# A change to a kernel

A Trainium2 kernel in raw Bass. Each change is traced through the code before it is run; then its result is given, and at the end why.

## The inputs

From the reference program:

~~~python
D_MODEL = 1024
BATCH = 1
SEQ = 1024
DEPTH = 2
DEC_BATCH = 8
DEC_SEQ = 4
PAST_LEN = 2048
PAGE_SIZE = 128
HEAD_DIM = 64
A_HEADS = 4
A_KV_HEADS = 2
IDX_HEADS = 4
IDX_DIM = 64
TOPK_MAX = 256
Q_BLOCK = 128
B_HEADS = 4
B_DK = 64
B_DV = 64
C_HEADS = 4
C_PATTERNS = ((128, 1), (512, 4), (2048, 16))
C_MAX_WINDOW = 2048
D_HEADS = 4
RET_DECAY_BASE = 5.0
ROPE_BASE = 10000.0
LIN_CHUNK = 64
N_BUCKETS = 32
MAX_DISTANCE = 2048
D_FF = -(-8 * D_MODEL // (3 * 256)) * 256
EPS = 1e-6
NEG_BIG = -1e30
F_FLOOR = 1e-30
D_IN = sum(w for _, w in IN_SPLITS)
MIX_WIDTH = (A_HEADS + C_HEADS + D_HEADS) * HEAD_DIM + B_HEADS * B_DV
kernel_name = 'hymba_style_dsa_hgrn2_dilated_retention_step'
F32 = jnp.float32
_drawn_inputs = setup_inputs
def setup_inputs(seed: int = 0) -> dict:
    key = jax.random.key(seed)
    ks = jax.random.split(key, 20)
    n_pages = PAST_LEN // PAGE_SIZE
    n_used = DEC_BATCH * n_pages
    n_pool = n_used + (n_used + 3) // 4
    c_buf = min(C_MAX_WINDOW, PAST_LEN)
    nrm = lambda k, shape, s: s * jax.random.normal(k, shape, F32)
    page_table = jax.random.permutation(ks[7], n_pool)[:n_used].reshape(DEC_BATCH, n_pages).astype(jnp.int32)
    return {
        'x_prompt': nrm(ks[0], (BATCH, SEQ, D_MODEL), 1.0),
        'x_sample': nrm(ks[1], (DEC_BATCH, DEC_SEQ, D_MODEL), 1.0),
        'cache_a_kv': nrm(ks[2], (DEPTH, n_pool, PAGE_SIZE, 2, A_KV_HEADS, HEAD_DIM), 1.0),
        'cache_a_kidx': nrm(ks[3], (DEPTH, n_pool, PAGE_SIZE, IDX_DIM), 1.0),
        'cache_c_kv': nrm(ks[4], (DEPTH, DEC_BATCH, c_buf, 2, C_HEADS, HEAD_DIM), 1.0),
        'state_hgrn': nrm(ks[5], (DEPTH, DEC_BATCH, B_HEADS, B_DK, B_DV), 1.0),
        'state_ret': nrm(ks[6], (DEPTH, DEC_BATCH, D_HEADS, HEAD_DIM, HEAD_DIM), 1.0),
        'page_table': page_table,
        'norm_mix': 1.0 + nrm(ks[8], (DEPTH, D_MODEL), 0.05),
        'w_in': nrm(ks[9], (DEPTH, D_MODEL, D_IN), D_MODEL ** -0.5),
        'hgrn_lb_logits': nrm(ks[10], (DEPTH, B_HEADS * B_DK), 1.0),
        'hgrn_norm': 1.0 + nrm(ks[11], (DEPTH, B_DV), 0.05),
        'rel_bias': nrm(ks[12], (N_BUCKETS, A_HEADS + C_HEADS), 0.1),
        'w_out': nrm(ks[13], (DEPTH, MIX_WIDTH, D_MODEL), MIX_WIDTH ** -0.5),
        'norm_ffn': 1.0 + nrm(ks[14], (DEPTH, D_MODEL), 0.05),
        'w_gate': nrm(ks[15], (DEPTH, D_MODEL, D_FF), D_MODEL ** -0.5),
        'w_up': nrm(ks[16], (DEPTH, D_MODEL, D_FF), D_MODEL ** -0.5),
        'w_down': nrm(ks[17], (DEPTH, D_FF, D_MODEL), D_FF ** -0.5),
        'norm_final': 1.0 + nrm(ks[18], (D_MODEL,), 0.05),
    }
def setup_inputs(seed=0):
    import zlib
    import numpy as np
    out = dict(_drawn_inputs(seed))
    spreads = {}
    factors = {'rel_bias': 4.374}
    for name, (base, spread) in spreads.items():
        noise = np.random.default_rng([zlib.crc32(name.encode()), seed]).standard_normal(out[name].shape)
        drawn = base * np.exp(spread * noise) if base else spread * noise
        out[name] = jnp.asarray(drawn.astype(out[name].dtype))
    for name, factor in factors.items():
        out[name] = (out[name] * factor).astype(out[name].dtype)
    return out
~~~

## The kernel

This version passes the check below. Parts that the changes do not touch are left out, as marked.

~~~python
from contextlib import ExitStack
import math
import numpy as np
import concourse.bass as bass
from concourse import mybir
F32 = mybir.dt.float32
F32R = mybir.dt.float32r
BF16 = mybir.dt.bfloat16
U32 = mybir.dt.uint32
I32 = mybir.dt.int32
ALU = mybir.AluOpType
ACT = mybir.ActivationFunctionType
AX = mybir.AxisListType.X
P = 128
D = 1024
DEPTH = 2
SEQ = 1024
NB, NT = 8, 4
NS = NB * NT
TT = SEQ + NS
# ... lines 21 to 25 left out
H = 4
FF = 2816
FR = FF // P
TOPK = 256
EPS = 1e-6
NEG = -1e30
F_FLOOR = 1e-30
SW = PAST + NS
CK = 896
CW_KEYS = CK + NS
SLOT = 8 * 132
NSLOT = 4
J_A, J_B, J_CV, J_C, J_D, J_OUT, J_GU = 0, 7, 15, 17, 21, 29, 37
PART = 6
NPART, LASTR = FR // PART, FR % PART
PJ = 2 * PART + KR
NJOBS = J_GU + NPART * PJ + 2 * LASTR + KR
_c = [0]
def _take(n):
    _c[0] += n
    return _c[0] - n
C_ONES, C_BD = _take(P), _take(P)
C_LM = _take(8 * P)
C_ID = C_LM
C_QD, C_KD = _take(2 * P), _take(2 * P)
C_QDS, C_KDS = _take(2 * NT), _take(2 * NT)
C_EBD = _take(2 * 16)
C_REP = _take(P)
C_TOK = _take(NS)
C_TRI = _take(P)
C_SEQM = _take(NS)
C_NM = _take(NB)
C_BITF = _take(32)
NCONST = _c[0]
DECAYS = H * (P + NS)
LINE = 2180
XO, MIX, AQ, AV, BI, CR, CV, SC, SS, QZA, WORK = (
    0, 8448, 16896, 20064, 21252, 23556, 27780, 30084, 35332, 34308, 37412)
SQ, ACC, VAR = (33664, 8448), (35776, 10560), (33664, 11616)
BR, WKEY, IQ, RELU, IQZ, IOWN, FLAGS = 0, 6336, 8448, 11616, 13664, 14176, 11616
IKB = [CR, CR + 2048, CR + 4096, BR]
NIK = len(IKB)
HALF = PAST // 2
KB = [WKEY, MIX, 14848]
SP, SPT = 10560, 12672
LOG = [10560, SC]
PTB = [14656, SC + 4096]
OSB = [QZA, SC + 6144]
BIAS = [[WKEY, SS], [0, 2048]]
# ... lines 75 to 90 stand in the diff
MIXD = MIX + 6 * TT
HNH, HDH = 8448, 16896
HDL = HDH + PART * TT
WH = HDL + PART * TT
SIL = WH + NSLOT * 1024
HT = SIL + 3 * CW
INIT, LSUM, LDIL, LOWN = 14000, QZA, SC, SC + 4 * 384
SCO = [0, 384, 896, 1536, 2304, 3200]
def build(nc, xT, wjobs, gains, consts, bits_u, ropet, decays, onehot, linemask, relb, lblog, ptab,
          ikT, kT_pool, v_pool, ckT, cv, sh, sr,
          yT, akT, aikT, avP, avS, ckTo, cvP, cvS, hgP, hgS, rtP, rtS):
    ctx = ExitStack()
    with ctx:
        def sb(name, shape, dt=F32, stack=ctx):
            return stack.enter_context(nc.sbuf_tensor(name, shape, dt))
        with ExitStack() as once:
            Hn = sb("Hn", [P, KR, TT], F32, once)
            WS = sb("WS", [P, NSLOT, SLOT], F32, once)
            U = sb("U", [P, WORK], F32, once)
        HnR = sb("HnR", [P, KR, TT], F32R)
        WSR = sb("WSR", [P, NSLOT, SLOT], F32R)
        sb("U_0", [P, HNH])
        HNHR = sb("HNHR", [P, KR, TT], F32R)
        HDHR = sb("HDHR", [P, PART * TT], F32R)
        HDLR = sb("HDLR", [P, PART * TT], F32R)
        WHR = sb("WHR", [P, NSLOT, 1024], F32R)
        sb("U_1", [P, WORK - SIL])
        X = U[:, XO:XO + KR * TT].rearrange("p (r t) -> p r t", t=TT)
        CT = sb("CT", [P, NCONST])
        BITU = sb("BITU", [P, 32], U32)
        GN = sb("GN", [P, 2 * KR * DEPTH + KR + DEPTH])
        LBL = sb("LBL", [P, 2, DEPTH])
        LBS = sb("LBS", [P, DEPTH, 2])
        sm = sb("sm", [P, 160])
        smu = sb("smu", [P, 32], U32)
        dgt = sb("dgt", [P, 2, P])
        idb = sb("idb", [P, P], BF16)
        PT = sb("PT", [1, NB * NPAGE], I32)
        PS = ctx.enter_context(nc.psum_tensor("PS", [P, 8, 512], F32))
        PSF = PS[:, :, :].rearrange("p b n -> p (b n)")
        Hnf = Hn[:, :, :].rearrange("p r t -> p (r t)")
        HLOG = Hnf[:, HL:HL + CW_KEYS]
        bline = nc.dram_tensor("bline", (8, LINE), F32, kind="Internal").ap()
        btile = nc.dram_tensor("btile", (8, P, SEQ), F32, kind="Internal").ap()
        bsamp = nc.dram_tensor("bsamp", (8, NT, SW), F32, kind="Internal").ap()
        xres = nc.dram_tensor("xres", (P, KR, TT), F32, kind="Internal").ap()
        dtok = nc.dram_tensor("dtok", (P, 6, TT), F32, kind="Internal").ap()
        dval = nc.dram_tensor("dval", (P, 2, 9 * P), F32, kind="Internal").ap()
        bdil = nc.dram_tensor("bdil", (H, NT, CW_KEYS), F32, kind="Internal").ap()
# ... lines 140 to 142 left out
        iq_in = {n: ctx.enter_context(nc.semaphore(f"iq_in{n}")) for n in range(4, NB)}
# ... lines 144 to 164 left out
        pj_ps, pj_ev = sem("pj_ps"), sem("pj_ev")
        pd_ps, pd_ev, pd_in, pd_rot, pd_val, pd_gate = (
            sem(f"pd_{q}") for q in ("ps", "ev", "in", "rot", "val", "gate"))
        pd_st = [sem(f"pd_st{i}") for i in range(3)]
        out_dma, x_out, x_in = sem("out_dma"), sem("x_out"), sem("x_in")
        sc_ps, sc_relu, sc_acc = sem("sc_ps"), sem("sc_relu"), sem("sc_acc")
        iqz0, iqz = sem("iqz0"), sem("iqz")
        ik_in = [sem(f"ik_in{i}") for i in range(4)]
        ss_ps, ss_relu, ss_wsel, ss_sum, ss_done = map(sem, ("ss_ps", "ss_relu", "ss_wsel", "ss_sum", "ss_done"))
        bi_in = [sem("bi_in0"), sem("bi_in1")]
        at_qk, at_add, at_exp, at_rc, at_tr, at_pt, at_pv, at_rb, at_mix = map(
            sem, ("at_qk", "at_add", "at_exp", "at_rc", "at_tr", "at_pt", "at_pv", "at_rb", "at_mix"))
        qz0, qz = sem("qz0"), sem("qz")
        kp_in = [sem("kp_in0"), sem("kp_in1"), sem("kp_in2")]
        vp_in = [sem("vp_in0"), sem("vp_in1"), sem("vp_in2")]
        cb_in = [sem(f"cb_in{i}") for i in range(4)]
        as_l1 = sem("as_l1")
        as_k, as_qk, as_max, as_exp, as_dg, as_tr, as_pt, as_v, as_os, as_ot, as_mix = map(
            sem, ("as_k", "as_qk", "as_max", "as_exp", "as_dg", "as_tr", "as_pt", "as_v", "as_os", "as_ot", "as_mix"))
        wo_ps, wo_add, wo_split, mx_split = map(sem, ("wo_ps", "wo_add", "wo_split", "mx_split"))
        tab_in, dec_in, st_in = sem("tab_in"), sem("dec_in"), sem("st_in")
        g_act, g_dec, g_gated = sem("g_act"), sem("g_dec"), sem("g_gated")
        g_qf, g_z, g_att, g_msk, g_msa, g_sat = map(
            sem, ("g_qf", "g_z", "g_att", "g_msk", "g_msa", "g_sat"))
        g_ready, g_tr, g_kn, g_kv, g_s, g_in, g_vb = map(
            sem, ("g_ready", "g_tr", "g_kn", "g_kv", "g_s", "g_in", "g_vb"))
        g_sin, g_skv, g_sst, g_o, g_sq, g_mean, g_cen, g_inv, g_gate, g_mix = map(
            sem, ("g_sin", "g_skv", "g_sst", "g_o", "g_sq", "g_mean", "g_cen", "g_inv", "g_gate", "g_mix"))
        gu_ps, gu_silu, gu_h = sem("gu_ps"), sem("gu_silu"), sem("gu_h")
        w_split, dn_ps, dn_add = sem("w_split"), sem("dn_ps"), sem("dn_add")
        sbias_in = sem("sbias_in")
        def cst(c, n):
            return CT[:, c:c + n]
        ident = cst(C_ID, P)
        def rows(base, n):
            return U[:, base:base + n * TT].rearrange("p (r t) -> p r t", t=TT)
        aq, iq, br, cr = rows(AQ, 3), rows(IQ, 3), rows(BR, 6), rows(CR, 4)
        na = U[:, AV:AV + 9 * 132].rearrange("p (i c) -> p i c", c=132)
        ncv = U[:, CV:CV + 9 * 256].rearrange("p (i c) -> p i c", c=256)
        nbi = U[:, BI:BI + 9 * 256].rearrange("p (i c) -> p i c", c=256)
        dr, zd, gate_d = Hn[:, 0:4, :], Hn[:, 4:8, :], Hn[:, 4:6, :]
        ndv = U[:, NDV:NDV + 2048].rearrange("p (i c) -> p i c", c=256)
        vown = (nbi[0:NS, 8, :], U[0:NS, DOWN:DOWN + 256])
        mixall = rows(MIX, KR)
        mixa, mixb, mixc, mixd = (mixall[:, 2 * m:2 * m + 2, :] for m in range(4))
        kld, qed = Hn[:, 0:2, :], Hn[:, 2:4, :]
        scs = [U[:, SC + SCO[i - 2]:SC + SCO[i - 2] + (i + 1) * P] for i in range(2, TILES)]
        ss = U[0:NS, SS:SS + SW]
        def bc(ap, axis, n):
# ... lines 214 to 219 stand in the diff
        WQ = sm[:, 8:44].rearrange("p (i h) -> p i h", h=4)
        WCOL = sm[:, 44:45]
        CNT, NEED, CGT = sm[:, 45:52], sm[:, 52:59], sm[:, 59:66]
        GMIX, GFFN, HG = sm[:, 66:74], sm[:, 74:82], sm[:, 82:83]
        LB, OML, EPSC = sm[:, 83:85], sm[:, 85:87], sm[:, 90:91]
        SMX, SRS, SRC = sm[:, 87:88], sm[:, 88:89], sm[:, 89:90]
        WSEL = sm[:, 96:128]
        THR, CAND, KEEP, SGN = smu[:, 0:7], smu[:, 7:14], smu[:, 14:21], smu[:, 21:28]
        THRF, CANDF = THR.bitcast(F32), CAND.bitcast(F32)
        NRM = ((nrm_sq, nrm_acc, nrm_sum, nrm_inv, 0), (nrm_sq, nrm_acc, nrm_sum, nrm_inv, 1),
               (first_sq, first_acc, first_sum, first_inv, 0))
        NRM_AT = (0, 1, 1)
        GFIN = GN[:, 2 * KR * DEPTH:2 * KR * DEPTH + KR]
        def slot(j, n):
            return WS[:, j % NSLOT, 0:n]
        def out_hi(m):
            s = m % NSLOT
            return HDHR[:, 4 * TT + s * 1024:4 * TT + (s + 1) * 1024] if s < 2 else HDLR[:, (s - 2) * 1024:(s - 1) * 1024]
        def mix_hi(k):
            return HDLR[:, 2048 + k * TT:2048 + (k + 1) * TT] if k < 4 else HDHR[:, (k - 4) * TT:(k - 3) * TT]
        SLOT_SUM = [16 * ((NJOBS - 1 - i) // NSLOT + 1) for i in range(NSLOT)]
        def loaded(eng, L, j, more=0):
            eng.wait_ge(w_in[j % NSLOT], L * SLOT_SUM[j % NSLOT] + 16 * (j // NSLOT + 1) + more * 16)
        proj = []
        for r in range(3):
            proj.append((J_A + r, "T", iq[:, r, :], 128))
        proj.append((J_A + 3, "N", na, 132))
        for r in range(3):
            proj.append((J_A + 4 + r, "T", aq[:, r, :], 128))
        for r in range(6):
            proj.append((J_B + r, "T", br[:, r, :], 128))
        for r in range(2):
            proj.append((J_B + 6 + r, "N", nbi[:, :, r * P:(r + 1) * P], 128))
        for r in range(2):
            proj.append((J_CV + r, "N", ncv[:, :, r * P:(r + 1) * P], 128))
        for r in range(4):
            proj.append((J_C + r, "T", cr[:, r, :], 128))
        PI, PA, PB, PCV, PC = range(0, 4), range(4, 7), range(7, 15), range(15, 17), range(17, 21)
        PROJ_NO = {q[0]: n for n, q in enumerate(proj)}
        def ffn_place(j):
            p = min((j - J_GU) // PJ, NPART)
            return p, j - J_GU - p * PJ, PART if p < NPART else LASTR
        def job_floats(j):
            if j == J_A + 3:
                return 8 * 132
            if j < J_GU:
                return 1024
            _, i, n = ffn_place(j)
            return 1024 if i < 2 * n else n * P
# ... lines 269 to 285 left out
        def selected(i):
            o = SC + (SCO[i - 3] if i > 2 else 704)
# ... lines 288 to 321 left out
        def _(pool):
# ... lines 323 to 325 left out
            with pool.Fori(0, DEPTH) as L:
# ... lines 327 to 343 left out
                for j in range(NSLOT, NJOBS):
                    if j == NSLOT:
                        for n in range(4, NB):
# ... lines 347 to 369 left out
        def _(sp):
# ... lines 371 to 374 left out
            with sp.Fori(0, DEPTH) as L:
# ... lines 376 to 404 left out
                    pages(sp, L, kT_pool, KB[n], kp_in[n], n)
                sp.wait_ge(pj_ev, 4 * (PA[-1] + 1))
                sp.wait_ge(out_dma, 48)
                store(lay(akT), aq[:, 2, :])
                sp.wait_ge(pj_ev, 4 * (PC[-1] + 1))
                store(lay(ckTo), cr[:, 2:4, :])
                store(lay(cvP), ncv[:, 0:8, :])
                store(lay(cvS), ncv[0:NS, 8, :])
                for n in (4, 6):
                    sp.wait_ge(as_k, n - 2)
                    pages(sp, L, kT_pool, KB[n % 3], kp_in[n % 3], n)
                for n in (2, 1, 4, 6):
                    if n < 3:
                        sp.wait_ge(as_k, (0, 8, 6)[n])
                    else:
                        sp.wait_ge(as_v, n - 2)
                    pages(sp, L, v_pool, KB[n % 3], vp_in[n % 3], n)
                sp.wait_ge(as_v, 7)
                sp.wait_ge(tile_tab, 16)
                bias_tiles(0, 0)
                for i in range(3):
                    sp.wait_ge(pd_st[i], 16 * (STAGED.count(i) + (i > 0)))
                bias_tiles(0, 1)
                def cached(pool_ap, n, dst):
                    sp.dma_start(dst, pool_ap[bass.ds(L * NB + n, 1)].rearrange("a p n -> (a p) n")).then_inc(cb_in[n % 4], 16)
                def held(n):
                    return Hnf[:, HK[n % 4]:HK[n % 4] + 2 * CK]
                sp.wait_ge(pd_ps, 24)
                for n in range(4):
                    cached(ckT, n, held(n))
                sp.wait_ge(ss_done, 3)
                sp.dma_start(U[64:80, DILB:DILB + CW_KEYS], bdil.rearrange("h t s -> (h t) s")).then_inc(sbias_in, 16)
                sp.wait_ge(as_k, NB + 4)
                for n in range(4, NB):
                    cached(ckT, n, held(n))
                sp.wait_ge(at_mix, NU)
                sp.dma_start(U[:, SIN:SIN + 1024], lay(sh)).then_inc(st_in, 16)
                sp.wait_ge(as_k, 2 * NB)
                for n in range(4):
                    cached(cv, n, held(n))
                sp.wait_ge(g_sst, 1)
                store(lay(hgP), U[:, ST + 7 * P:ST + 8 * P])
                store(lay(hgS), U[:, SIN:SIN + 1024])
                bias_tiles(1, 0)
                sp.wait_ge(as_v, NB + 4)
                sp.dma_start(dr, dtok[:, 0:4, :]).then_inc(pd_in, 16)
                sp.dma_start(U[:, COS:COS + TT], ropet[:, 0:TT]).then_inc(tab_in, 16)
                sp.dma_start(U[:, SIN_T:SIN_T + TT], ropet[:, TT:2 * TT]).then_inc(tab_in, 16)
                for o in range(0, P, 64):
# ... lines 454 to 463 stand in the diff
                sp.dma_start(U[:, SIN:SIN + 1024], lay(sr)).then_inc(st_in, 16)
# ... lines 465 to 471 stand in the diff
                                 dval[:, r, 0:8 * P].rearrange("p (i c) -> p i c", c=P)).then_inc(pd_val, 16)
                sp.wait_ge(as_mix, 2)
                sp.dma_start(X[:, 0:4, :], xres[:, 0:4, :]).then_inc(x_in, 16)
                sp.wait_ge(g_sat, 2)
                sp.dma_start(gate_d, dtok[:, 4:6, :]).then_inc(pd_gate, 16)
                sp.wait_ge(g_mix, 1)
                sp.dma_start(X[:, 4:8, :], xres[:, 4:8, :]).then_inc(x_in, 16)
                sp.wait_ge(g_sst, 2)
                store(lay(rtP), U[:, ST + 7 * P:ST + 8 * P])
                store(lay(rtS), U[:, SIN:SIN + 1024])
                sp.wait_ge(out_dma, 176)
                sp.wait_ge(layer_done, 4 * (L + 1))
                sp.sem_inc(scrap, 1)
                sp.sem_clear(range(layer_sems[0].num, layer_sems[-1].num + 1))
                sp.sem_inc(layer_go, 1)
            sp.wait_ge(nrm_done, 6)
            sp.dma_start(yT, Hn[:, :, :]).then_inc(out_dma, 16)
            sp.wait_ge(out_dma, 16)
        @block.tensor
        def _(pe):
            mm = pe.matmul
            pe.wait_ge(init_in, 7 * 16)
            for q in range(5):
                mm(PS[0:8, q, 0:436], U[0:32, INIT + 2 * LINE:INIT + 2 * LINE + 8],
                   U[0:32, INIT + q * 436:INIT + (q + 1) * 436],
                   start=True, stop=True).then_inc(line_ps, 1)
            def norm_sums(which):
                _, acc, done, _, base = NRM[which]
                o = ACC[NRM_AT[which]]
                for c in range(NCH):
                    pe.wait_ge(acc, 9 * base + 6 + c + 1)
                    mm(PS[:, (6 + c) % 8, 0:CW], cst(C_ONES, P), U[:, o + c * CW:o + (c + 1) * CW],
                       start=True, stop=True).then_inc(done, 1)
            def project(L, nos):
                for n in nos:
                    j, kind, _, nc_ = proj[n]
                    loaded(pe, L, j)
                    if n >= 2:
                        pe.wait_ge(pj_ev, 4 * (n - 1))
                    base = (n % 2) * 3
                    w = slot(j, 8 * nc_).rearrange("p (k c) -> p k c", c=nc_)
                    if kind == "T":
                        for c in range(NCH):
                            for k in range(KR):
                                if n == 0 and k % 4 == 0:
                                    pe.wait_ge(nrm_done, 2 * c + k // 4 + 1)
                                i = mm(PS[:, base + c, 0:CW], w[:, k, :], Hn[:, k, c * CW:(c + 1) * CW],
                                       start=k == 0, stop=k == KR - 1)
                    else:
# ... lines 521 to 560 left out
            def attend(k, q_at, k_at, v_at):
# ... lines 562 to 609 left out
                for s in range(NU + 2):
# ... lines 611 to 621 left out
                    if k == 0 and s == NU:
                        pe.wait_ge(at_add, 2 * NU)
                        c_keys(range(4, NB), (0, 1))
# ... lines 625 to 642 left out
            def lane(n):
                g = n % 4
                return slice(32 * g, 32 * g + 32)
            def sample_a(L):
                pe.wait_ge(pj_ev, 4 * (PC[-1] + 1))
                pe.wait_ge(qz, 1)
                def scores(seqs):
# ... lines 650 to 654 left out
                    for b in range(5):
                        for n in seqs:
# ... lines 657 to 659 left out
                            m = mm(PS[lane(n), b, 0:512 if b < 4 else NS], q, k, start=n < 4, stop=False,
# ... lines 661 to 669 left out
                def values(seqs):
# ... lines 671 to 675 left out
                    for j in range(NPAGE):
                        for n in seqs:
                            p = SPT + j * P
                            o = KB[n % 3] + j * P
                            m = mm(PS[lane(n), 1, n // 4 * P:n // 4 * P + P], U[:, p:p + P][:, lane(n)], U[:, o:o + P],
# ... lines 681 to 705 left out
                for n in range(NB):
                    p = SPT + 16 * P
                    mm(PS[lane(n), 1, n // 4 * P:n // 4 * P + P], U[0:NS, p:p + P][:, lane(n)], na[0:NS, 8, 0:P],
# ... lines 709 to 714 left out
                retain(L, 5)
                retain(L, 6)
                values((7,))
                retain(L, 7, (0,))
                pe.wait_ge(as_os, 1)
                for b in range(2):
                    m = pe.transpose(PS[:, 0, b * P:(b + 1) * P], U[:, SP + b * P:SP + (b + 1) * P], ident)
                m.then_inc(as_ot, 1)
                retain(L, 7, (1, 2))
                pe.wait_ge(pd_ev, 3 * 8)
            def c_keys(seqs, banks):
                for n in seqs:
                    pe.wait_ge(cb_in[n % 4], 16 * (n // 4 + 1))
                for hp in range(2):
                    for at, col, w in ((0, 0, 512), (1, 0, 384), (1, 384, NS)):
                        for n in seqs:
                            q = U[:, QZC[hp] + n * 32:QZC[hp] + n * 32 + 32]
                            o = HK[n % 4] + hp * CK + at * 512
                            k = cr[:, 2 + hp, SEQ:TT] if col else Hnf[:, o:o + w]
                            m = mm(PS[lane(n), banks[at], col:col + w], q, k, start=hp == 0 and col == 0,
                                   stop=False, skip_group_check=True)
                            if hp and col:
                                m.then_inc(as_k, 1)
            def c_bias(banks):
                b0, b1 = banks
                mm(PS[:, b1, 384:384 + NS], CT[0:NS, C_REP:C_REP + P], CT[0:NS, C_SEQM:C_SEQM + NS],
                   start=False, stop=False, skip_group_check=True).then_inc(as_qk, 1)
                pe.wait_ge(as_qk, 2)
                pe.wait_ge(sbias_in, 32)
                rep = CT[64:80, C_REP:C_REP + P]
                mm(PS[:, b0, :], rep, U[64:80, DILB:DILB + 512], start=False, stop=True, skip_group_check=True)
                mm(PS[:, b1, 0:384], rep, U[64:80, DILB + 512:DILB + CK], start=False, stop=True, skip_group_check=True)
                mm(PS[:, b1, 384:384 + NS], rep, U[64:80, DILB + CK:DILB + CW_KEYS], start=False, stop=True,
                   skip_group_check=True).then_inc(as_qk, 1)
            def c_turn():
                pe.wait_ge(as_dg, 2)
                for b in range(2):
                    for j in range(4 * b, 4 * b + 4):
                        w = P if j < 7 else NS
                        m = mm(PS[0:w, 4 + b, (j % 4) * P:(j % 4 + 1) * P], HLOG[:, j * P:j * P + w], DG(0),
                               start=True, stop=True)
                    m.then_inc(as_tr, 1)
            def c_values(seqs, bank):
                for n in seqs:
                    mm(PS[lane(n), bank, 0:256], U[0:NS, CPT[7]:CPT[7] + P][:, lane(n)], ncv[0:NS, 8, :],
                       start=True, stop=False, skip_group_check=True)
                for n in seqs:
                    pe.wait_ge(cb_in[n % 4], 16 * (n // 4 + 3))
                for j in range(7):
# ... lines 764 to 770 stand in the diff
            def c_mix():
                pe.wait_ge(as_os, 3)
                for q in range(4):
                    o = OSC[q // 2] + q % 2 * P
                    m = pe.transpose(PS[:, 5, q * P:(q + 1) * P], U[:, o:o + P], ident)
                m.then_inc(as_ot, 1)
            def gla(k, steps):
                base = len(STEPS_B) * k
                nbd = (nbi, ndv)[k]
                kl, qe = (kg, qf) if k == 0 else (kld, qed)
                att = att_units(k)
                def o_at(h, c):
                    a, r = (h % 2) * 64, h // 2
                    return PS[a:a + 64, 2 * r + c // 4, (c % 4) * P:(c % 4 + 1) * P]
                def keys(l, a, r):
                    return zd[a:a + 64, 2 + r, :] if k == 1 else kg[a:a + 64, r, :]
                def quer(l, a, r):
                    return zd[a:a + 64, r, :] if k == 1 else (br if l == 0 else qf)[a:a + 64, r, :]
                def transposes(r):
                    for c in range(TILES):
                        m = pe.transpose(PS[:, 6 + c // 4, (c % 4) * P:(c % 4 + 1) * P], kl[:, r, c * P:(c + 1) * P],
                                         ident)
                    m.then_inc(g_tr, 1)
                def values(r):
                    for c in range(TILES):
                        for a in range(2):
                            h = a + 2 * r
                            m = mm(o_at(h, c), nbd[:, c, h * 64:(h + 1) * 64], att[:, r, a, c, :],
                                   start=c % 4 == 0, stop=False, skip_group_check=True)
                def products(r):
                    for c in range(TILES):
                        for a in range(2):
                            h = a + 2 * r
                            m = mm(PS[a * 64:a * 64 + 64, 5 - r, c * 64:(c + 1) * 64],
                                   klt[:, r, c, a * 64:a * 64 + 64], nbd[:, c, h * 64:(h + 1) * 64],
                                   start=True, stop=True, skip_group_check=True)
                    m.then_inc(g_kv, 1)
                pe.wait_ge(g_ready, k + 1)
                for s, (l, r, half) in enumerate(steps):
                    if s == 2:
                        (c_turn, c_mix)[k]()
                    u = base + s
                    if l == 1:
                        pe.wait_ge(g_qf, 1)
                    elif l >= 2:
                        pe.wait_ge(g_z, 2 * (l - 2) + r + 1)
                    if s >= 3 and s - 3 < NB_DVE:
                        pe.wait_ge(g_msk, NB_DVE * k + s - 2)
                    elif s >= 3:
                        pe.wait_ge(g_msa, s - 3 - NB_DVE + 1)
# ... lines 821 to 870 left out
                for n in range(NB):
# ... lines 872 to 965 left out
            with pe.Fori(0, DEPTH) as L:
# ... lines 967 to 984 left out
                head_mean(0, rows(ZB, 2), (g_sq, 1), g_mean, 1, ((1, 3, 6), (4, 5, 7)))
# ... lines 986 to 993 left out
                c_values(range(4, NB), 4)
# ... lines 995 to 1007 left out
        def _(act):
            def copy(out, in_):
                return act.activation(out, in_, ACT.Copy)
# ... lines 1011 to 1053 left out
            act.dma_start(bdil[:, :, CK:CW_KEYS], own[4:8]).then_inc(line_tab, 16)
# ... lines 1055 to 1057 left out
            act.dma_start(bdil[:, :, 384:CK], bass.AP(line, o + 1536, [[LINE, H], [-1, NT], [1, 512]])
                          ).then_inc(line_tab, 16)
            act.dma_start(btile, bass.AP(line, 1155, [[LINE, 8], [-1, P], [1, SEQ]])).then_inc(tile_tab, 16)
            def project(nos):
                for n in nos:
# ... lines 1063 to 1070 left out
                    else:
                        for b in range(NCH):
                            m = 3 if b < 2 else 2
                            copy(dst[:, 3 * b:3 * b + m, :], PS[:, base + b, 0:m * nc_].rearrange(
                                "p (i c) -> p i c", c=nc_)).then_inc(pj_ev, 1)
                        copy(dst[0:NS, 8, :], PS[0:NS, base + 2, 2 * nc_:3 * nc_]).then_inc(pj_ev, 1)
# ... lines 1077 to 1096 left out
            def spread_iq():
                act.wait_ge(iqz0, 1)
                for h in range(H):
                    a = (h % 2) * 64
                    for g in range(2):
                        copy(diag_rows(IQZ + g * 4 * NT, h)[g * 64:g * 64 + 64, 0:4],
                             sample_cols(iq[:, h // 2, :])[a:a + 64, g * 4:g * 4 + 4])
                for g in range(2):
                    i = copy(U[g * 64:g * 64 + 64, IOWN:IOWN + NS], iq[0:64, 2, SEQ:TT])
# ... lines 1106 to 1120 left out
            def attend(k):
                for s in range(NU + 2):
                    if k == 0 and s == NU // 2:
                        act.wait_ge(as_k, NB + 4)
                        copy(HLOG, PSF[:, 0:CW_KEYS]).then_inc(as_l1, 1)
# ... lines 1126 to 1134 left out
                    if s >= 2:
# ... lines 1136 to 1140 left out
                        copy(U[:, o:o + P], PS[:, 7, 0:P]).then_inc(at_rb, 1)
            def retain(i, chunks=range(NCH)):
                at = STAGE[STAGED[i]]
                for c in chunks:
# ... lines 1145 to 1147 left out
                    if i < 6:
                        copy(U[:, at + c * CW:at + (c + 1) * CW], PS[:, 5 + c, 0:CW]).then_inc(pd_ev, 1)
                    elif c < 2:
                        copy(U[:, at + c * 384:at + (c + 1) * 384], PS[:, 5 + c, 0:384]).then_inc(pd_ev, 1)
                    else:
                        copy(U[:, at + 768:at + 1024], PS[:, 7, 0:256])
                        copy(U[0:NS, at + 1024:at + 1152], PS[0:NS, 7, 256:384]).then_inc(pd_ev, 1)
                if chunks[-1] == NCH - 1:
                    act.wait_ge(pd_ev, 3 * i + 3)
                    if i < 6:
                        act.dma_start(dtok[:, i, :], U[:, at:at + TT]).then_inc(pd_st[STAGED[i]], 16)
                    else:
                        act.dma_start(dval[:, i - 6, 0:1024], U[:, at:at + 1024]).then_inc(pd_st[STAGED[i]], 16)
                        act.dma_start(dval[0:NS, i - 6, 1024:1152], U[0:NS, at + 1024:at + 1152]
                                      ).then_inc(pd_st[STAGED[i]], 16)
            def sample_a():
                act.wait_ge(out_dma, 16 * 7)
                retain(0)
                retain(1)
                act.wait_ge(pd_st[0], 32)
                act.wait_ge(as_max, 1)
                act.activation(U[:, SP:SP + SW], PSF[:, 0:SW] , ACT.Exp, bias=SMX, scale=E ** -0.5,
                               accum_out=SRS).then_inc(as_exp, 1)
                retain(2, (0,))
                for b in range(5):
                    if b == 4:
                        retain(2, (1,))
                    act.wait_ge(as_tr, b + 1)
                    if b == 4:
                        copy(U[0:NS, SPT + 2048:SPT + 2176], PS[0:NS, 0, 0:P]).then_inc(as_pt, 1)
                    else:
                        copy(U[:, SPT + b * 512:SPT + (b + 1) * 512], PS[:, (0, 2, 3, 4)[b], :]).then_inc(as_pt, 1)
                retain(2, (2,))
                act.wait_ge(ss_done, 3)
                for i in range(3, 7):
                    retain(i)
                act.wait_ge(as_v, NB)
                copy(U[:, SP:SP + 256], PS[:, 1, 0:256]).then_inc(as_os, 1)
                retain(7, (0,))
                act.wait_ge(as_ot, 1)
                for h in range(H):
                    r = h // 2
                    i = copy(tokens(mixa[:, h % 2, :])[r * 64:r * 64 + 64],
                             pairs(PS[r * 64:r * 64 + 64, 0, NT * h:NT * h + 1], 144))
                i.then_inc(as_mix, 1)
                retain(7, (1, 2))
            def c_exp():
                act.wait_ge(as_max, 2)
                act.activation(HLOG, HLOG, ACT.Exp, bias=SMX, scale=-E ** -0.5, accum_out=SRS).then_inc(as_exp, 1)
            def c_turn():
                act.wait_ge(as_tr, 6)
# ... lines 1199 to 1205 stand in the diff
                copy(U[:, OSC[half]:OSC[half] + 256], PS[:, (7, 4)[half], 0:256]).then_inc(as_os, 1)
            def c_mix():
                act.wait_ge(as_ot, 2)
                for h in range(H):
                    r, a = h // 2, (h % 2) * 64
                    o = r * P + NT * h
                    i = copy(tokens(mixc[:, r, :])[a:a + 64], pairs(PS[a:a + 64, 5, o:o + 1], 272))
                i.then_inc(as_mix, 1)
            def evict_b():
                att = att_units(0)
                for s in range(NB_DVE, len(STEPS_B)):
                    l, r, _ = STEPS_B[s]
                    w, n = 1 << (l - 1), 1 << (7 - l)
                    act.wait_ge(g_att, s + 1)
                    if s < NB_DVE + 2:
                        act.wait_ge(g_msk, s - 1)
                    prod = PSF[:, 1024 * (s % 3):1024 * (s % 3 + 1)].rearrange("p (g n w) -> p g n w", n=n, w=w)
                    dst = att[:, r].rearrange("p a c t -> p (a c) t")
                    for b in range(n):
                        p = 2 * w * b
                        i = copy(dst[p:p + w, :, p + w:p + 2 * w], prod[p:p + w, :, b, :])
                    i.then_inc(g_msa, 1)
            def states(k):
                for r in range(2):
                    act.wait_ge(g_tr, 3 * k + r + 1)
                    copy(U[:, KT + r * 1024:KT + (r + 1) * 1024], PSF[:, 3072:4096]).then_inc(g_kn, 1)
                act.wait_ge(g_tr, 3 * k + 3)
                copy(U[0:NS, KTS:KTS + 256], PS[0:NS, 7, 0:256]).then_inc(g_kn, 1)
                mix = (mixb, mixd)[k]
                act.wait_ge(g_sin, k + 1)
                for r in range(2):
                    copy(mix[:, r, SEQ:TT], PS[:, 6, r * NS:(r + 1) * NS])
                act.wait_ge(g_in, k + 1)
                for r in range(2):
                    i = copy(mix[:, r, 0:SEQ], PSF[:, 1024 * r:1024 * (r + 1)])
                i.then_inc(g_o, 1)
            def norm_b():
                z1 = rows(ZI, 2)
                act.drain()
                act.activation(rows(ZB, 2), mixb, ACT.Square).then_inc(g_sq, 1)
                act.activation(br[:, 4:6, :], br[:, 4:6, :], ACT.Silu).then_inc(g_gate, 1)
                c_out(0)
                act.activation(sm[:, 159:160], EPSC, ACT.Exp)
                act.wait_ge(g_mean, 1)
                for c, b in enumerate((1, 3, 6)):
                    copy(z1[:, 0, c * CW:(c + 1) * CW], PS[:, b, 0:CW])
                copy(z1[:, 1, 0:2 * CW].rearrange("p (c w) -> p c w", w=CW), PS[:, 4:6, 0:CW])
                copy(z1[:, 1, 2 * CW:TT], PS[:, 7, 0:CW])
            def inverse_b():
                z1 = rows(ZI, 2)
                act.activation(z1, z1, ACT.Ln, bias=EPSC)
                act.drain()
                act.activation(z1, z1, ACT.Exp, scale=-0.5).then_inc(g_inv, 1)
            def finish_d():
                z0, z1 = Hn[:, 0:2, :], Hn[:, 2:4, :]
                act.wait_ge(g_cen, 1)
                act.activation(z0, mixd, ACT.Square).then_inc(g_sq, 1)
                act.wait_ge(pd_gate, 16)
                act.activation(gate_d, gate_d, ACT.Silu).then_inc(g_gate, 1)
                act.wait_ge(g_mean, 3)
                for r in range(2):
                    act.activation(z1[:, r, :].rearrange("p (c w) -> p c w", w=CW), PS[:, 3 * r:3 * r + 3, 0:CW],
                                   ACT.Ln, bias=EPSC)
                act.drain()
                act.activation(z1, z1, ACT.Exp, scale=-0.5).then_inc(g_inv, 1)
            def gates(f, n):
                for t in range(3 * n):
                    act.wait_ge(gu_ps, f * (3 * PART) + t + 1)
                    act.activation(U[:, SIL + (t % 3) * CW:SIL + (t % 3 + 1) * CW], PS[:, 2 * (t % 3), 0:CW],
                                   ACT.Silu).then_inc(gu_silu, 1)
            with act.Fori(0, DEPTH) as L:
                project(PI)
                act.drain()
                spread_iq()
                score()
                act.wait_ge(ss_sum, 1)
                project(PA)
                act.drain()
                spread_q(0)
                project(PB)
                project(PCV)
                project(PC)
                act.activation(br[:, 0:2, :], br[:, 0:2, :], ACT.Silu).then_inc(g_act, 1)
# ... lines 1289 to 1309 left out
                act.wait_ge(g_mix, 2)
# ... lines 1311 to 1323 left out
        def _(v):
# ... lines 1325 to 1349 left out
            for t in range(NT):
# ... lines 1351 to 1354 left out
                v.tensor_copy(U[0:8, LOWN + t * NS:LOWN + (t + 1) * NS].rearrange("p (n k) -> p n k", k=NT),
                              bc(U[0:8, o:o + NT], 1, NB)).then_inc(line_sb, 1)
# ... lines 1357 to 1583 left out
            def states(k):
# ... lines 1585 to 1592 left out
                for h in range(H):
                    i = tt(out=U[0:NS, VB + h * 512:VB + (h + 1) * 512].rearrange("p (n e) -> p n e", n=NB),
                           in0=bc(vown[k][:, h * 64:(h + 1) * 64], 1, NB),
                           in1=bc(CT[0:NS, C_NM:C_NM + NB], 2, 64), op=ALU.mult)
# ... lines 1597 to 1610 left out
                st = U[:, SIN:SIN + 1024].rearrange("p (n r e) -> p n r e", n=NB, r=2)
# ... lines 1612 to 1615 left out
                for r in range(2):
                    i = tt(out=st[:, :, r, :], in0=PS[:, 4 + r, :].rearrange("p (n e) -> p n e", n=NB),
# ... lines 1618 to 1691 left out
            def finish_b():
                v.wait_ge(g_inv, 1)
                tt(out=mixb, in0=mixb, in1=rows(ZI, 2), op=ALU.mult).then_inc(g_mix, 1)
                v.drain()
            def rope(part, r):
                cos, sin = U[:, COS:COS + TT], U[:, SIN_T:SIN_T + TT]
# ... lines 1698 to 1706 left out
            def decay_d():
                v.drain()
                for dst, zr, c0, c1 in ((kld, 2, C_KD, C_KDS), (qed, 0, C_QD, C_QDS)):
                    for r in range(2):
                        for lo, w, n, c in ((0, P, TILES, c0), (SEQ, NT, NB, c1)):
# ... lines 1712 to 1715 left out
            def gla_d():
                att = att_units(1)
                dec = U[:, DEC:DEC + H * P].rearrange("p (r a t) -> p r a t", r=2, a=2)
                v.wait_ge(dec_in, 16)
# ... lines 1720 to 1724 left out
                for a in range(2):
                    i = tt(out=ats[:, a::2, :], in0=PS[0:NS, 6 + a, 0:2 * NS].rearrange("p (r t) -> p r t", r=2),
                           in1=U[0:NS, DEC + H * P:DEC + DECAYS].rearrange("p (h t) -> p h t", h=H)[:, a::2, :],
                           op=ALU.mult)
                i.then_inc(g_sat, 1)
            def finish_d(L):
# ... lines 1731 to 1745 left out
                tt(out=mixd, in0=mixd, in1=gate_d, op=ALU.mult).then_inc(g_mix, 1)
# ... lines 1747 to 1832 left out
def _constants():
# ... lines 1834 to 1847 left out
    decays = np.zeros((P, DECAYS), f)
    for h in range(H):
        decays[:, h * P:(h + 1) * P] = np.where(t >= s, np.exp(np.maximum(t - s, 0) * lg[h]), 0)
        decays[0:NS, H * P + h * NS:H * P + (h + 1) * NS] = np.where(
# ... lines 1852 to 1870 left out
    ct[0:NS, C_NM:C_NM + NB] = tok[:, None] // NT == np.arange(NB)[None]
# ... lines 1872 to 1884 left out
    return ct, np.ascontiguousarray(bits), rope, decays, onehot, line.astype(f)
def _columns():
    off, c = {}, 0
    for name, w in (("aq", 256), ("ak", 128), ("av", 128), ("aiq", 256), ("aik", 64), ("aiw", 4), ("bq", 256),
                    ("bf", 256), ("bi", 256), ("bg", 256), ("cq", 256), ("ck", 256), ("cv", 256), ("dq", 256),
# ... lines 1890 to 1893 left out
    jobs = {
# ... lines 1895 to 1898 left out
        J_CV: [r("cv", a, 128) for a in (0, 128)],
# ... lines 1900 to 1902 left out
def _layout(inp):
# ... lines 1904 to 1911 left out
    turned = np.r_[0:64, 128:192, 64:128, 192:D]
    w_out = inp["w_out"][:, turned].reshape(DEPTH, KR, P, KR, P).transpose(0, 3, 2, 1, 4)
# ... lines 1914 to 1934 left out
    ck = ck[:, :, idx].reshape(DEPTH * NB, CK, 2, 2, P)
    ckT = ck[:, :, 0].transpose(0, 3, 2, 1).reshape(DEPTH * NB, P, 2 * CK)
    cv = ck[:, :, 1].reshape(DEPTH * NB, 7, P, 2 * P).transpose(0, 2, 1, 3).reshape(DEPTH * NB, P, 7 * 256)
    st = lambda a: a.reshape(DEPTH, NB, 2, P, E).transpose(0, 3, 1, 2, 4).reshape(DEPTH, P, 1024)
    ct, bits, rope, decays, onehot, line = _constants()
    return {
        "xT": xT, "wjobs": padded, "gains": gains, "consts": ct, "bits_u": bits,
        "ropet": rope, "decays": decays, "onehot": onehot, "linemask": line, "relb": inp["rel_bias"], "lblog": lbl,
        "ptab": inp["page_table"].reshape(1, -1), "ikT": ikT, "kT_pool": kv[:, :, 0].transpose(0, 2, 1),
        "v_pool": kv[:, :, 1], "ckT": ckT, "cv": cv, "sh": st(inp["state_hgrn"]), "sr": st(inp["state_ret"]),
# ... lines 1945 to 1948 left out
def kernel(**inputs):
# ... lines 1950 to 1964 left out
    akv_s = np.stack([ak[:, SEQ:], o["avS"].reshape(DEPTH, NS, 2, E)], 2).reshape(DEPTH, NB, NT, 2, 2, E)
# ... lines 1966 to 1969 left out
    ckv_s = np.stack([ck[:, SEQ:], o["cvS"].reshape(DEPTH, NS, H, E)], 2).reshape(DEPTH, NB, NT, 2, H, E)
    sp = lambda a: a.reshape(DEPTH, 2, E, 2, E).transpose(0, 3, 1, 2, 4).reshape(DEPTH, 1, H, E, E)
    ss = lambda a: a.reshape(DEPTH, 2, E, NB, 2, E).transpose(0, 3, 4, 1, 2, 5).reshape(DEPTH, NB, H, E, E)
    c = np.ascontiguousarray
    return (c(y[None, 0:SEQ]), c(y[SEQ:].reshape(NB, NT, D)), c(akv_p), c(akv_s), c(aik[:, None, 0:SEQ]),
            c(aik[:, SEQ:].reshape(DEPTH, NB, NT, E)), c(ckv_p), c(ckv_s), c(sp(o["hgP"])), c(ss(o["hgS"])),
            c(sp(o["rtP"])), c(ss(o["rtS"])))
~~~

## The check

Each version is built for the chip and then run in the instruction-level simulator with its race detector on. The run must end, and the outputs must be finite and agree with the reference within bounds. A version can fail by a data race, a semaphore race, a deadlock, NaN or inf, wrong values, a read of memory that it has not written, or a refusal by the build. The simulator fills memory that was never written with NaN and refuses most reads of bytes that still belong to an earlier tile.

## Change 1, to the kernel above

~~~diff
--- before.py
+++ after.py
@@ -75,16 +75,16 @@
 PAIRS = [((0, 2), (1, 3)), ((0, 1), (2, 3))]
 FIRST, TIES = FLAGS + 2100, WORK - 1536
 QF, KG, TB, ATT_B, ATT_D = AQ, AQ + 2 * TT, WKEY, 12672, AQ
-ZB, ZI = AQ, WKEY
+ZB, ZI = AQ, MIX + 6 * TT
 TW = [0, 528, 264, 128, 64, 32, 16, 8]
 KT = SC
 ST, SIN, VB, KTS, ATS = KT + 2048, KT + 3072, KT + 4096, KT + 6144, KT + 6400
 DILB, QZC, OSC = SC + 2816, [SC + 1280, SC + 1984], [AQ + 4 * CK, AQ + 4 * CK + 256]
 HK = [0, 2 * CK, 4 * CK, 6 * CK]
 HL = 8 * CK
-VC = [MIX + 6 * TT, 4 * TT, AQ, AQ + 2 * CK]
-CPT = [SC + 6528 + j * P for j in range(6)] + [AQ - P, BI - 132]
-COS, SIN_T, DEC = BI, BI + TT, SC + 6528
+VC = [4 * TT + 2 * CK, 4 * TT, AQ, AQ + 2 * CK]
+CPT = [SC + 6528 + j * P for j in range(6)] + [None, BI - 132]
+COS, SIN_T, DEC = BI, BI + TT, 4 * TT + 4 * CK
 NDV, DOWN = 20992, 29504
 STAGE = [10496, 34308, 34308 + 9 * P]
 STAGED = [0, 0, 1, 2, 1, 2, 1, 2]
@@ -214,6 +214,8 @@
             dims = [list(q) for q in ap.ap]
             dims.insert(axis, [0, n])
             return bass.AP(ap.tensor, ap.offset, dims)
+        def turned(j):
+            return dgt[:, 1, :] if j == 6 else U[:, CPT[j]:CPT[j] + P]
         def DG(u):
             return dgt[:, u % 2, :]
         MX, RS, RC = sm[:, 140:144], sm[:, 144:148], sm[:, 148:152]
@@ -454,10 +456,10 @@
                     for a, z in ((0, 32), (32, 0)):
                         sp.dma_start(zd[o + z:o + z + 32], dtok[o + a:o + a + 32, 0:4, :]).then_inc(pd_rot, 16)
                 bias_tiles(1, 1)
-                cached(cv, 4, U[:, VC[0]:VC[0] + 2 * CK])
+                sp.dma_start(U[:, DEC:DEC + DECAYS], decays).then_inc(dec_in, 16)
                 sp.wait_ge(g_gated, 1)
                 sp.wait_ge(g_mean, 1)
-                for n in range(5, NB):
+                for n in range(4, NB):
                     cached(cv, n, U[:, VC[n - 4]:VC[n - 4] + 2 * CK])
                 sp.wait_ge(out_dma, 144)
                 sp.wait_ge(at_mix, 2 * NU)
@@ -465,7 +467,6 @@
                 sp.dma_start(U[0:NS, DOWN:DOWN + 256].rearrange("p (r c) -> p r c", r=2), dval[0:NS, :, 8 * P:9 * P]
                              ).then_inc(pd_val, 16)
                 sp.wait_ge(as_v, 2 * NB)
-                sp.dma_start(U[:, DEC:DEC + DECAYS], decays).then_inc(dec_in, 16)
                 sp.wait_ge(g_ready, 2)
                 for r in range(2):
                     sp.dma_start(ndv[:, :, r * P:(r + 1) * P],
@@ -764,7 +765,7 @@
                     for n in seqs:
                         o = j * 256
                         v = U[:, VC[n - 4] + o:VC[n - 4] + o + 256] if n >= 4 else Hnf[:, HK[n] + o:HK[n] + o + 256]
-                        m = mm(PS[lane(n), bank, 0:256], U[:, CPT[j]:CPT[j] + P][:, lane(n)], v,
+                        m = mm(PS[lane(n), bank, 0:256], turned(j)[:, lane(n)], v,
                                start=False, stop=j == 6, skip_group_check=True)
                         if j == 6:
                             m.then_inc(as_v, 1)
@@ -1199,7 +1200,7 @@
                 copy(U[:, CPT[0]:CPT[0] + 512], PS[:, 4, :]).then_inc(as_pt, 1)
                 act.wait_ge(as_tr, 7)
                 copy(U[:, CPT[4]:CPT[4] + 256], PS[:, 5, 0:256])
-                copy(U[:, CPT[6]:CPT[6] + P], PS[:, 5, 256:384])
+                copy(turned(6), PS[:, 5, 256:384])
                 copy(U[0:NS, CPT[7]:CPT[7] + P], PS[0:NS, 5, 384:512]).then_inc(as_pt, 1)
             def c_out(half):
                 act.wait_ge(as_v, NB + 4 * half + 4)
~~~

### Trace

1. The hunks, in order.
- `ZI` moves from `WKEY` to `MIX + 6 * TT`.
- `VC[0]` moves from `MIX + 6 * TT` to `4 * TT + 2 * CK`.
- `CPT[6]` becomes `None` and `DEC` moves to `4 * TT + 4 * CK`.
- `turned(j)` is added: `dgt[:, 1, :]` for j == 6, otherwise the CPT column block.
- SP: the `decays` load takes the place of the cv load for n = 4. That load joins the loop behind `g_gated` and `g_mean`, and the later `decays` load is removed.
- PE `c_values` and ACT `c_turn` use `turned`.

2. Addresses. TT = 1056 and CK = 896.
- `ZI` is 14784..16896, the bytes of `mixd`.
- `VC` is 6016..7808, 4224..6016, 16896..18688 and 18688..20480.
- `DECAYS` = 4·160 = 640, so `DEC` is 7808..8448 and stops exactly at `MIX`.
- `CPT[0..5]` is 36612..37380 and `CPT[7]` is 21120..21248.
- The new ranges of VC and DEC do not overlap one another.

3. Does the new `ZI` meet a live tenant? `ATT_B` starts at 12672 and holds 2·2·8·128 = 4096 floats, to 16768. PE reads it in `gla(0)`. ACT writes `z1` only after `act.wait_ge(g_mean, 1)`, which follows those matmuls in PE order; the Trainium skill states that matmuls complete in program order. The old `VC[0]` and `CPT[6]` in this range have both moved away. The next writer is ACT `states(1)` into `mixd`, behind `g_sin` 2 and `g_in` 2. Those come from `gla(1)`, which starts at `pe.wait_ge(g_ready, k + 1)`. The VectorE call order that places `finish_b` before that increment is left out. No conflict shows in the printed lines.

4. Does `VC[0]` at 6016..7808 meet `br[:, 4:6, :]` at 4224..6336? The overlap is 6016..6336. ACT applies Silu to the gate, VectorE consumes it, and SP waits `g_gated` 1 before the load; `VC[1]` in the same rows has the same guard. The part from 6336 was `ZI`, which has left, and `TB`, a table for `gla(0)` by its place in the B constants. SP has already passed `g_sst` 1 and `g_mean` 1. Closed as far as the printed lines go.

5. Is `DEC` loaded too early? The load follows `sp.wait_ge(g_sst, 1)` and `sp.wait_ge(as_v, NB + 4)`. Earlier tenants of 7808..8448 include `KB[0]` (6336..8384) for the A pages, the k = 0 bias tile at `WKEY`, and `TB`. The A pages end by `as_v` 8 and the bias tile by `at_mix` NU, both waited for earlier. The k = 1 bias tiles start at 0 and 2048, and with two heads of 1024 columns they end at 4096. The TB readers belong to B, and `g_sst` 1 follows them. No live reader shows.

6. Is `DEC` overwritten too early? `X[:, 4:8, :]` is 4224..8448 and covers it. That load follows `sp.wait_ge(g_sat, 2)` and `g_mix` 1. The `i.then_inc(g_sat, 1)` in `gla_d` is on the last instruction that reads `DEC`, and VectorE is strict FIFO. The same X load covers `VC[0]` and `VC[1]`, whose PE readers end at `as_v` 16, and `sp.wait_ge(as_v, 2 * NB)` remains ahead of it. Closed.

7. Semaphores. `dec_in` still receives 16 once per layer, and `v.wait_ge(dec_in, 16)` stands. `cb_in[0]` receives ckT 0, ckT 4, cv 0, cv 4, so 64 in total. `c_values` for n = 4 waits 16·(1+3) = 64, and for n = 0 it waits 48. The load of n = 4 now waits for `g_mean` 1, as n = 5..7 already did, and PE gives `g_mean` in `head_mean(0, ...)` ahead of `c_values(range(4, NB), 4)`. No new cycle appears.

8. Legality of `turned(6)`. `dgt[:, 1, :]` is SBUF F32, 128 by 128. ACT writes all 128 partitions from PSUM bank 5, and PE reads `[:, lane(n)]` as the stationary operand. Shape, dtype and partitions match the old block. The increment of `as_pt` on the following `CPT[7]` copy covers this write too, by ACT order.

9. Who else owns `dgt[:, 1, :]`? `DG(u)` returns `dgt[:, u % 2, :]`, which looks like a two-deep ring of diagonals indexed by a unit number. `c_turn` on PE uses only `DG(0)`, so slot 1 is not its operand. A modulo-2 index has a purpose only for a caller that steps u, and `attend` runs NU units with `at_rc`, `at_rb` and `RC`. ACT there copies `PS[:, 7, 0:P]` with `at_rb`, the shape of a reciprocal spread over partitions by a diagonal. The body that would show `DG(u)` is left out, so this user is inferred.

10. Lifetime of block 6. It is written in `gla(0)` at step 2 (`c_turn`). Its first reader is the values pass for sequences 0..3, ending at `as_v` 12. Its second is `c_values(range(4, NB), 4)`, which comes after `head_mean(0, ...)`. Does `attend(1)` fall between? Its bias tiles are loaded after `g_sst` 1, so it runs after B's states. SP waits `at_mix` 2·NU before `as_v` 2·NB. The cv loads for 4..7 start only at `g_mean`, and running `attend(1)` first would hide them. Eight lines are left out between `head_mean(0)` and the second `c_values`, with room for that call. The exact place is not printed, but the SP order points to `attend(1)` first.

11. Run with that order. Unit 0 takes slot 0. Unit 1 makes VectorE write a diagonal of reciprocals into `dgt[:, 1, :]`, over the transposed probabilities of keys 768..895. By the last odd unit the slot holds that unit's diagonal. `c_values(range(4, NB), 4)` at j = 6 then multiplies `turned(6)[:, lane(n)]`, now slices of a diagonal, by the cached values. Blocks 0..5 and 7 are intact, since 36612..37380 and 21120..21248 hold no ring. The sample C outputs of sequences 4..7 become finite and wrong. The old place AQ − P was clear of this ring.

12. Would it be a race first? The ring writes are ordered behind PE through attend's semaphores. The second `c_values` follows in PE order, after PE has consumed those diagonals. All accesses would be ordered, so the wrong data is read without a detector report.

13. Weighing. The address moves, the counts and the early `DEC` load close on `g_gated`, `g_mean`, `g_sat` and `as_v`. The remaining fault is block 6 placed in a ring slot that odd units of `attend(1)` reuse before its second reader. It rests on two inferences about left-out lines: that `attend` uses `DG(u)`, and that it precedes the second values pass. The forecast is wrong values in the sample C heads of sequences 4..7, with a pass possible if either inference fails.

Verdict before the run: it gives wrong values (chance of passing: 33 in 100).

### Result

The version failed with a data race.

~~~text
RaceCondition: Single-core race (core 0)
WRITE(U) without proper synchronization with prior op READ(U) which is DVE instruction #888, but this WRITE is only synchronized with DVE instructions through #883.
Prior Instruction I-16135 : DVE TensorTensor wait:S[g_inv]>=1 out=[dt.float32@U_set+10560:[[37412, 128], [1, 2112]]] in=[dt.float32@U_set+10560:[[37412, 128], [1, 2112]], dt.float32@U_set+14784:[[37412, 128], [1, 2112]]] op=AluOpType.mult  update:S[g_mix]++1
Current Instruction I-14431 : ACT Activation wait:S[g_sin]>=2 out=[dt.float32@U_set+15808:[[37412, 128], [1, 32]]] in=[dt.float32@PS_set+3072:[[4096, 128], [1, 32]], 0, 1, 0] func=ActivationFunctionType.Copy 
~~~

## Trying a fix

The message names two owners of U from 14784. DVE's `finish_b` multiply, the prior op with `g_mix`++1, reads all 2112 columns. ACT's copy writes 32 columns at 15808 = 14784 + 1024, which is `mixd[:, 0, SEQ:TT]` in `states(1)`. The line `ZI = AQ, MIX + 6 * TT` put the factor there. `g_sin` 2 orders ACT only after DVE #883, not after #888. ACT needs `g_mix` 1 before the first group of `mixd` copies; moving `ZI` back would hit the new `VC[0]` and `DEC`. Steps 9 to 11 name a likely second fault: odd units of `attend(1)` reuse `dgt[:, 1, :]` while block 6 waits for its last reader. A third slot outside the modulo-2 ring holds that block.

~~~diff
--- before.py
+++ after.py
@@ -124,5 +124,5 @@
         sm = sb("sm", [P, 160])
         smu = sb("smu", [P, 32], U32)
-        dgt = sb("dgt", [P, 2, P])
+        dgt = sb("dgt", [P, 3, P])
         idb = sb("idb", [P, P], BF16)
         PT = sb("PT", [1, NB * NPAGE], I32)
@@ -216,5 +216,5 @@
             return bass.AP(ap.tensor, ap.offset, dims)
         def turned(j):
-            return dgt[:, 1, :] if j == 6 else U[:, CPT[j]:CPT[j] + P]
+            return dgt[:, 2, :] if j == 6 else U[:, CPT[j]:CPT[j] + P]
         def DG(u):
             return dgt[:, u % 2, :]
@@ -1234,4 +1234,6 @@
                 copy(U[0:NS, KTS:KTS + 256], PS[0:NS, 7, 0:256]).then_inc(g_kn, 1)
                 mix = (mixb, mixd)[k]
+                if k == 1:
+                    act.wait_ge(g_mix, 1)
                 act.wait_ge(g_sin, k + 1)
                 for r in range(2):
~~~

`g_mix` 1 is raised by the multiply itself, so every later `mixd` copy follows its reads. The wait sits after the `g_kn` copies, which leaves PE its inputs. A deadlock needs `finish_b` to stand behind a wait for `g_o` 2, which is unlikely but unprinted. The third slot adds 512 bytes per partition; the printed tensors then total about 212,536 of about 212,800 bytes, so a left-out allocation could overflow. A further race hidden by the first is possible. Chance of passing: 73 in 100.

The patched version passed the check.

The run confirms the wait on `g_mix` 1: it cures the fault without a deadlock, and the build accepts the larger `dgt`. The patched version was not run on a chip. The third slot guards against a fault guessed from left-out lines, and no run shows that it was needed; it costs 512 bytes per partition. "A deadlock needs `finish_b` to stand behind a wait for `g_o` 2" is too narrow: a wait on any later ACT work would do.

## Why change 1 failed

A buffer's next writer on another engine needs a wait that covers the last reader of the old contents. The rule comes from the message, and the Trainium skill's architecture page agrees: engines run in parallel, and unsynchronised access to the same memory is a real hazard.

Before the change `ZI` was at `WKEY`, 6336..8448, which `mixd` does not touch. Its later overwriter, the `X[:, 4:8, :]` load, waits `sp.wait_ge(g_mix, 1)`. A chip could multiply `mixb` by retention outputs (not run).

The trace in hindsight. Step 3 went wrong. It found the right writer, "ACT `states(1)` into `mixd`, behind `g_sin` 2 and `g_in` 2", then closed with "No conflict shows in the printed lines". Nothing showed that either semaphore follows `finish_b`.

The printed code pointed the other way. SP waits `g_sat` 2, which `gla_d` raises on VectorE, and afterwards waits separately for `g_mix` 1 before loading X over the old `ZI`. That second wait would be idle if `finish_b` came before `gla_d`. It suggests that `finish_b` runs after `gla_d`, and so likely after what feeds `g_sin` 2.

Steps 9 to 11 built a wrong-values fault from inferred uses of `dgt[:, 1, :]` and an inferred call order. The failing run ended in a data race, and the patched version moved block 6 along with adding the wait, so neither run bears that fault out. Step 13's statement that the address moves close is false for `ZI`.

To carry over. When a scratch buffer moves onto another tensor's bytes, take its last reader and the new bytes' next writer on another engine, and require an order that puts the write after that reader has finished: a wait on the reader's own increment, or on one that is itself ordered after it. A wait that the old address's overwriter needed is a hint that the new one needs it too.
